# A change to a kernel

A Trainium2 kernel in raw Bass. Each change is traced through the code before it is run; then its result is given, and at the end why.

## The inputs

From the reference program:

~~~python
D_MODEL = 1024
BATCH = 1
SEQ = 256
DEPTH = 2
CHUNK = 64
Q_BLOCK = 128
N_A_LAYERS = DEPTH // 2
N_B_LAYERS = DEPTH - N_A_LAYERS
SSM_GROUP = 16
SSM_GROUPS = D_MODEL // SSM_GROUP
SSM_STATE = 64
DT_MIN = 0.001
DT_MAX = 0.1
N_HEADS = 16
QK_NOPE_DIM = 64
QK_ROPE_DIM = 32
V_HEAD_DIM = 64
Q_LORA_RANK = 256
KV_LORA_RANK = 256
ROPE_THETA = 10000.0
ATTN_SCALE = 1.0 / math.sqrt(QK_NOPE_DIM + QK_ROPE_DIM)
D_FF = ((8 * D_MODEL + 3 * 256 - 1) // (3 * 256)) * 256
EPS = 1e-6
HEAD_DIM = 64
MEM_LEN = 256
MEM_HEADS = 4
MEM_W = MEM_HEADS * HEAD_DIM
MIX_W = D_MODEL
BR_W = MIX_W - MEM_W
A_HEADS = BR_W // HEAD_DIM
B_HEADS = BR_W // (2 * HEAD_DIM)
LORA_W = 64
LORA_A = 64
N_A = DEPTH // 2
N_B = DEPTH - N_A
A_SHIFT = 3 * BR_W + LORA_W + LORA_A
A_IN = A_SHIFT + BR_W + 2 * MEM_W
B_IN = 2 * BR_W + 2 * MEM_W
NORM_EPS = 1e-6
LNX_EPS = 64e-5
_drawn_inputs = setup_inputs
def setup_inputs(seed=0):
    out = dict(first_inputs(seed))
    for name, value in second_inputs(seed + 1).items():
        if name != "x":
            out[name + "_2"] = value
    return out
def setup_inputs(seed=0):
    import zlib
    import numpy as np
    out = dict(_drawn_inputs(seed))
    spreads = {}
    factors = {'norm1_g': 7.839,
     'norm2_g': 2.709,
     's5_lam_re': 200.0,
     's5_b_glu': 8.0,
     'kv_ada_b': 3.423,
     'kv_norm_g': 8.0,
     'kv_a_norm_g': 8.0,
     'k_nope_norm_g': 8.0,
     'k_rope_norm_g': 8.0,
     'mla_q_norm_g': 8.0,
     'mla_q_nope_norm_g': 8.0,
     'mla_q_rope_norm_g': 8.0,
     'mem_norm_2': 8.0,
     'a_lnx_b_2': 22.008,
     'b_lam_k1_2': 25.53,
     'post_norm_2': 2.799,
     'a_w2_2': 8.0,
     'a_a0_2': 8.0,
     'a_a2_2': 3.308,
     'a_k_k_2': 8.0,
     'a_k_a_2': 8.0,
     'a_r_k_2': 2.908,
     'a_lnx_w_2': 8.0,
     'kv_norm_2': 8.0,
     'b_lam_q2_2': 2.921,
     'b_lam_k2_2': 32.109,
     'b_subln_2': 22.161}
    for name, (base, spread) in spreads.items():
        noise = np.random.default_rng([zlib.crc32(name.encode()), seed]).standard_normal(out[name].shape)
        drawn = base * np.exp(spread * noise) if base else spread * noise
        out[name] = __import__('jax').numpy.asarray(drawn.astype(out[name].dtype))
    for name, factor in factors.items():
        out[name] = (out[name] * factor).astype(out[name].dtype)
    return out
~~~

## The kernel

This version passes the check below. Parts that the changes do not touch are left out, as marked.

~~~python
from contextlib import ExitStack
import math
import numpy as np
import concourse.bass as bass
from concourse import mybir
F32 = mybir.dt.float32
I32 = mybir.dt.int32
ALU = mybir.AluOpType
ACT = mybir.ActivationFunctionType
AX_X = mybir.AxisListType.X
P = 128
T = 256
D = 1024
# ... lines 14 to 23 left out
H1, DN, DR, DV = 16, 64, 32, 64
DQK = DN + DR
# ... lines 26 to 36 left out
HB = 6
# ... lines 38 to 42 left out
SLOTS = 6
# ... lines 44 to 63 left out
def shape_constants():
# ... lines 65 to 95 left out
    for l in range(6):
        b = 1 << l
        hi, lo = t[None, :], row[:, None]
# ... lines 99 to 102 left out
    bias = np.zeros((P, HB, 2, T), np.float32)
# ... lines 104 to 136 left out
def blocks_kernel(nc, a, constants, out):
    ctx = ExitStack()
    with ctx:
# ... lines 140 to 156 left out
        psum = ctx.enter_context(nc.psum_tensor("psum", [P, 8, 512], F32))
        sems = {}
        def done(name):
            if name not in sems:
                sems[name] = ctx.enter_context(nc.semaphore(name))
            return sems[name]
# ... lines 163 to 169 left out
        use = {}
# ... lines 171 to 174 left out
            def step(self):
                self.n += 1
                self.last = (done(self.name), self.n)
                return done(self.name), 1
            def signals(self, name):
                made[name] = made.get(name, 0) + 1
                self.last = (done(name), made[name])
                return done(name), 1
            def empties(self, key):
                b, n = use[key]
                self.last = (emptied[b], n)
                return emptied[b], 1
        def next_bank(key, pool="a"):
            b = POOLS[pool][turns[pool] % len(POOLS[pool])]
            turns[pool] += 1
            n = bank_uses[b]
            bank_uses[b] += 1
            use[key] = (b, n + 1)
            return emptied[b], n
        def fills(key):
            return filled[use[key][0]], 1
        def filled_at(key):
            b, n = use[key]
            return filled[b], n
        def emptied_at(key):
            b, n = use[key]
            return emptied[b], n
        def bank_of(key):
            return psum[:, use[key][0], :]
# ... lines 204 to 208 left out
        ident, ones, half = con("ident"), con("ones"), con("half")
# ... lines 210 to 319 left out
        v1 = m1(2 * D).rearrange("p (b n) -> p b n", n=D)
        HEADS_AT = m1.o
        qh = m1(H1 * T).rearrange("p (h t) -> p h t", t=T)
        kh = m1(H1 * T).rearrange("p (h t) -> p h t", t=T)
        k_sq = kh[:, :, :].rearrange("p h t -> p (h t)")[:, 0:2 * H1 * DN].rearrange("p (b h n) -> p b h n", b=2, n=DN)
        q_sq = qh[:, :, :].rearrange("p h t -> p (h t)")[:, 0:2 * H1 * DQK].rearrange("p (b h n) -> p b h n", b=2, n=DQK)
        o1 = m1(KC * T).rearrange("p (k t) -> p k t", t=T)
# ... lines 327 to 333 left out
        pslots = m1(SLOTS * T).rearrange("p (i t) -> p i t", t=T)
        tslots = m1(4 * T).rearrange("p (i t) -> p i t", t=T)
        soft = m1(3 * 32).rearrange("p (m u) -> p m u", u=32)
# ... lines 337 to 395 left out
        both = f2(SLOTS * 2 * T).rearrange("p (s c t) -> p s c t", c=2, t=T)
# ... lines 397 to 403 left out
        def head(u):
            h = u // 2
            return slice(h % 2 * HD, h % 2 * HD + HD), h // 2, slice(u % 2 * P, u % 2 * P + P)
        def memory(l):
# ... lines 408 to 415 left out
                return mixT[l][r, NBR + c, t]
            return Attention(
                f"memory{l}", 2 * MW // HD, query, key, lambda u: T,
                lambda u, kb: v_mem[l][:, kb, u // 2 * HD:u // 2 * HD + HD], dst, lambda u: (u // 2 % 2 * HD, HD),
                (pslots2, tslots2, soft2))
        UPDATES = [None, ("dn", 0), ("wo1",), ("dn", 1)]
        class Attention:
            def __init__(self, name, n, query, key, keys, value, dst, width, buffers):
# ... lines 424 to 437 stand in the diff
            rows_ = w.rearrange("(k p) n -> p k n", p=P)
            for i in order or range((n_cols + 255) // 256):
                m = min(256, n_cols - 256 * i)
                weights.append((rows_[:, :, 256 * i:256 * i + m], (rows_.shape[1], m), (*name, i)))
        def swiglu_weights(l):
            wg, wu = [a[x][l].rearrange("(k p) n -> p k n", p=P) for x in ("ffn_w_gate", "ffn_w_up")]
            wd = a["ffn_w_down"][l].rearrange("(j k p) n -> j p k n", k=2, p=P)
            for j in range(NDN + 1):
# ... lines 446 to 463 left out
        for i in range(2):
            weights.append((a["mla_w_uq"][0].rearrange("(k p) n -> p k n", p=P)[:, :, i * 8 * DQK:(i + 1) * 8 * DQK],
                            (2, 8 * DQK), ("q1", i, 1, 1)))
# ... lines 467 to 479 left out
        place, turn, before = [], [], []
        for i, (_, _, key) in enumerate(weights):
# ... lines 482 to 498 left out
        def _(eng):
            pe = Program("tensor")
            def mm(dst, w, x, first=True, last=True):
                return eng.matmul(dst, w, x, start=first, stop=last)
# ... lines 503 to 506 left out
            def vector_columns(i, pool):
                eng.wait_ge(done(f"vectors{i}_landed"), 16 * VEC_LOADS[i])
                eng.wait_ge(*next_bank(("vec", i), pool))
                eng.transpose(bank_of(("vec", i))[:, 0:VEC_N[i]], rows[0:VEC_N[i], i * P:(i + 1) * P],
                              ident[0:VEC_N[i], 0:VEC_N[i]]).then_inc(*fills(("vec", i)))
# ... lines 512 to 601 left out
            def kernel_columns(i):
# ... lines 603 to 606 left out
                eng.matmul(ps, ident[0:P5, :], skip[:, i * 512:(i + 1) * 512], start=True, stop=False,
                           skip_group_check=True)
                for x in range(4):
                    last = eng.matmul(ps[:, x * P:(x + 1) * P], kern[:, 4 * i + x, :], ident, start=False, stop=True,
                                      skip_group_check=True)
# ... lines 612 to 665 left out
            def own_inputs(kh, r):
                eng.wait_ge(*next_bank(("y5", kh, r), "b"))
                for x in range(4):
                    for k4 in range(4):
                        g = 32 * kh + 8 * k4 + 2 * x + r
                        eng.matmul(y5_at(kh, r, k4, x), U[:, g, :], toep4[:, :, g, :], start=x == 0, stop=False,
                                   skip_group_check=True)
# ... lines 673 to 680 left out
            def state_outputs(b):
                eng.wait_ge(done("states_ready"), 1)
                eng.wait_ge(done("ca_ready"), 2 * (b + 1) + (BJ - 2 if b else 0))
                kh = b // 2
# ... lines 685 to 730 left out
            for i in range(2, 4):
                eng.wait_ge(*emptied_at(("gt", i)))
# ... lines 733 to 814 left out
            def attend(at, steps=None):
                def scores(u):
                    key = ("s", at.name, u)
                    eng.wait_ge(*next_bank(key))
                    ps = bank_of(key)
                    mm(ps[:, 0:at.keys(u)], at.query(u), at.key(u)).then_inc(*fills(key))
                def transposes(u):
                    key = ("pt", at.name, u)
                    eng.wait_ge(done("prob_" + at.name), u + 1)
                    eng.wait_ge(*next_bank(key, "b"))
                    ps = bank_of(key).rearrange("p (b q) -> p b q", q=P)
                    for kb in range(at.keys(u) // P):
                        last = eng.transpose(ps[:, kb, :], at.pslots[:, u % SLOTS, kb * P:(kb + 1) * P], ident)
                    last.then_inc(*fills(key))
                def values(u):
                    key = ("o", at.name, u)
                    eng.wait_ge(*emptied_at(("pt", at.name, u)))
                    eng.wait_ge(*next_bank(key, "b"))
                    ps = bank_of(key)
                    r, m = at.width(u)
                    nb = at.keys(u) // P
                    for kb in range(nb):
                        last = mm(ps[r:r + m, 0:P], at.value(u, kb), at.tslots[:, u % 4, kb * P:(kb + 1) * P],
                                  kb == 0, kb == nb - 1)
                    last.then_inc(*fills(key))
                for u in steps or range(at.n + LAG + 1):
                    if u < at.n:
                        scores(u)
                    if LAG <= u < at.n + LAG:
                        transposes(u - LAG)
                    if u > LAG:
                        values(u - LAG - 1)
# ... lines 847 to 906 left out
            for i, (name, src) in enumerate((("ckvT", "kva"), ("cqT", "cqt"))):
# ... lines 908 to 911 left out
                for b in range(2):
                    eng.wait_ge(*emptied_at((src, b)))
                    for k in range(2):
                        last = eng.transpose(ps[:, k, b, :], latent_tok[i][:, b, k * P:(k + 1) * P], ident)
                last.then_inc(*fills(name))
            eng.wait_ge(*emptied_at("ckvT"))
            for name, x, width, pool in (("kv", latent[0], 4 * P, "a"), ("q1", latent[1], 4 * DQK, "b")):
# ... lines 919 to 944 left out
            for name, x, pool in (("kT1", k_tok1, "s"), ("qT1", q_tok1, "b")):
                for b in range(2):
                    eng.wait_ge(done(name + "_ready"), b + 1)
                    for g in range(H1 // 4):
# ... lines 949 to 951 left out
                        for h in range(4):
                            last = eng.transpose(ps[0:DQK, h, :], x[:, b, 4 * g + h, :], ident)
                        last.then_inc(*fills(key))
                        if name == "kT1":
                            v_mem_part(4 * b + g)
            keep_warm(3)
            for name in ("kT1", "qT1"):
# ... lines 959 to 966 stand in the diff
            keep_warm(7)
            project("a_in", hT3, A_IN, ready=("h_scaled", 4 * KC), order=A_ORDER[0:4])
            eng.wait_ge(done("w2_landed"), 32)
            eng.wait_ge(done("tanh_ready"), 1)
            for i in range(NBR // 2):
                if i == NBR // 2 - 1:
                    project("a_in", hT3, A_IN, order=A_ORDER[4:5])
# ... lines 974 to 1134 left out
            for i in range(4):
# ... lines 1136 to 1139 left out
                for j in range(2):
                    for k in range(KC) if i > 1 else range(NBR):
                        if i == 0 and j == 0:
                            eng.wait_ge(done("mixed"), KC - NBR + k + 1)
                        last = eng.matmul(ps[:, j, :], out0[i][0][:, k, j * P:(j + 1) * P], mixT[0][:, k, :],
                                          start=(i > 1 and j == 0 and k == 0), stop=(k == (KC if i > 1 else NBR) - 1),
                                          skip_group_check=True)
# ... lines 1147 to 1237 left out
        def _(sp):
# ... lines 1239 to 1246 left out
            def load_vectors(tiles):
                for name, (tile, r, n) in VEC_AT.items():
                    if tile in tiles:
                        src, width = vector_source(name)
                        sp.dma_start(rows[r:r + n, tile * P:tile * P + width], src)\
                          .then_inc(done(f"vectors{tile}_landed"), 16)
            for dst, src in ((lam_rows[:, 0, :], a["s5_lam_re"][0].rearrange("(j r) n -> j (r n)", r=2)),
                             (lam_rows[:, 1, :], a["s5_lam_im"][0].rearrange("(j r) n -> j (r n)", r=2)),
                             (lam_rows[:, 2, 0:2], a["s5_log_dt"][0].rearrange("(j r) -> j r", r=2))):
                sp.dma_start(dst, src).then_inc(done("poles_landed"), 16)
            for m, x in enumerate(("s5_b_re", "s5_b_im")):
                sp.dma_start(raw[m * J5:(m + 1) * J5, :], a[x][0].rearrange("(j r) n q -> j (r n q)", r=2))\
                  .then_inc(done("b_landed"), 16)
            sp.wait_ge(done("rows_clear"), 1)
            load_vectors((0,))
            for m, x in enumerate(("s5_c_re", "s5_c_im")):
                dst = raw[(2 + m) * J5:(3 + m) * J5, :].rearrange("j (q r n) -> j q r n", r=2, n=N5)
                for r in range(2):
                    sp.dma_start(dst[:, :, r, :], a[x][0].rearrange("(j r) q n -> j r q n", r=2)[:, r])\
                      .then_inc(done("c_landed"), 16)
            groups = [a["norm1_g"][0], a["ada_b"][0, 0:D], a["ada_b"][0, D:2 * D], a["s5_d"][0]]
            for m, x in enumerate(groups):
                sp.dma_start(group_rows[:, m, :], x.rearrange("(g q) -> g q", q=P5)).then_inc(done("groups_landed"), 16)
            x4 = a["x"][0].rearrange("(c s) (k n) -> k c s n", s=L5, k=4)
            for k in range(4):
                sp.dma_start(xC_in[32 * k:32 * k + 32, :, :], x4[k]).then_inc(done("xc_landed"), 16)
            sp.dma_start(xN, a["x"][0].rearrange("(b p) d -> p b d", p=P)).then_inc(done("x_landed"), 16)
            load_vectors((1, 2))
            def load(i):
                if before[i] is not None:
                    key = weights[before[i]][2]
                    if key[0] == "down":
                        sp.wait_ge(done("down_used"), (NDN - 1) * key[1] + key[2] + 1)
                    else:
# ... lines 1281 to 1287 stand in the diff
            for t in range(L5 - 1):
                n = P5 * (t + 1)
                sp.dma_start(toep[P - n:P, t, :], toep[0:n, L5 - 1, :]).then_inc(done("toeplitz_landed"), 16)
            for i in range(RING):
                held = max(x for x in range(WIDE) if x % (ARING + RING) == ARING + i)
                sp.wait_ge(*ada_taken(held))
                load(i)
            for i in range(WIDE + ARING, EARLY):
                sp.wait_ge(*ada_taken(i - ARING))
                sp.dma_start(early_slots[i % ARING], ada_source[i]).then_inc(done(f"ada_beside{i % ARING}_landed"), 16)
            for i in range(RING, len(weights)):
                load(i)
            for i in range(4):
                sp.wait_ge(done("result_ready"), i + 1)
                sp.dma_start(out[0][i // 2 * P:(i // 2 + 1) * P, i % 2 * 512:i % 2 * 512 + 512],
                             out_rows[:, i // 2, i % 2 * 512:i % 2 * 512 + 512]).then_inc(done("out_written"), 16)
            sp.wait_ge(done("out_written"), 16 * 4)
        @block.vector
        def _(eng):
# ... lines 1307 to 1310 left out
            def ts(dst, x, s1, s2, op0, op1=ALU.bypass):
                return V.tensor_scalar(dst, x, s1, s2, op0, op1)
# ... lines 1313 to 1315 left out
            def ada_panel():
# ... lines 1317 to 1322 left out
                if k == 0:
                    if blk > EARLY // KC:
                        eng.wait_ge(*filled_at(("row", blk - 1)))
                    ts(acc[:, :], w, c_act[:, 0:1], None, ALU.mult).then_inc(*v.signals("ada_used"))
# ... lines 1327 to 1329 left out
            def ada_bias(blk):
                to = ADA_ORDER[blk]
                name, at = ("ada_b", 16 * to) if to < 6 else ("kv_ada_b", 0)
                dst, bias = ada[:, to * 16:to * 16 + 16], cols(name, at, 16)
                if blk < EARLY // KC:
                    eng.wait_ge(*emptied_at(("ada", blk)))
                    tt(dst, dst, bias, ALU.add).then_inc(*v.step())
# ... lines 1337 to 1358 left out
            V.reciprocal(small[:, 13, :], small[:, 12, :]).then_inc(*v.step())
# ... lines 1360 to 1365 left out
            ts(small[:, 7, :], small[:, 6, :], 1.0 / TWO_PI, ROUND, ALU.mult, ALU.add).then_inc(*v.step())
            eng.wait_ge(*v.last)
            ts(small[:, 8, :], small[:, 7, :], -ROUND, None, ALU.add).then_inc(*v.step())
# ... lines 1369 to 1375 left out
            ts(small[:, 7, :], small[:, 6, :], math.pi / 2, None, ALU.add).then_inc(*v.step())
            eng.wait_ge(*v.last)
            ts(small[:, 8, :], small[:, 7, :], math.pi, -TWO_PI, ALU.is_gt, ALU.mult).then_inc(*v.step())
# ... lines 1379 to 1392 left out
            ts(small[:, 14, :], powr[:, 1, :], -1.0, None, ALU.add).then_inc(*v.step())
# ... lines 1394 to 1461 left out
            V.reciprocal(ss[:, 0, :], ss[:, 2, :]).then_inc(*v.signals("xc_rstd"))
# ... lines 1463 to 1468 left out
            tt(skip.rearrange("q (g p) -> q g p", p=P5), grp[0:P5, 3, :].unsqueeze(2).to_broadcast([P5, G5, P5]),
               ident[0:P5, 0:P5].unsqueeze(1).to_broadcast([P5, G5, P5]), ALU.mult).then_inc(*v.signals("skip_ready"))
# ... lines 1471 to 1484 left out
            ts(step4[:, 0, 1, :], powi[:, L5, :], -1.0, None, ALU.mult).then_inc(*v.step())
# ... lines 1486 to 1536 left out
            def inverse_root(key):
                eng.wait_ge(*emptied_at(key))
                V.reciprocal(rstd, stat[:, T:2 * T]).then_inc(*v.step())
# ... lines 1540 to 1574 left out
            def attend(at, steps=None):
                for u in steps or range(at.n + LAG + 1):
                    if u < at.n:
                        key = ("s", at.name, u)
                        eng.wait_ge(*filled_at(key))
                        V.tensor_reduce(at.soft[:, 0, u:u + 1], bank_of(key)[:, 0:at.keys(u)], AX_X, ALU.max, negate=True)\
                            .then_inc(*v.signals("max_" + at.name))
                    if 1 <= u <= at.n:
                        w = u - 1
                        eng.wait_ge(*emptied_at(("s", at.name, w)))
                        V.reciprocal(at.soft[:, 2, w:w + 1], at.soft[:, 1, w:w + 1]).then_inc(*v.step())
                        eng.wait_ge(*v.last)
                        x = at.pslots[:, w % SLOTS, 0:at.keys(w)]
                        ts(x, x, at.soft[:, 2, w:w + 1], None, ALU.mult).then_inc(*v.signals("prob_" + at.name))
                    if u > LAG:
                        w = u - LAG - 1
                        eng.wait_ge(*filled_at(("o", at.name, w)))
                        ps = bank_of(("o", at.name, w))
                        r, m = at.width(w)
                        V.tensor_copy(at.dst(w), ps[r:r + m, 0:P]).then_inc(*v.empties(("o", at.name, w)))
# ... lines 1595 to 1616 left out
            for b in range(2):
                ts(angle[:, 0, b, :], con("inv_freq"), pos_f[:, b:b + 1], None, ALU.mult).then_inc(*v.step())
            ang = [angle[:, i, :, :] for i in range(3)]
            eng.wait_ge(*v.last)
            ts(ang[1], ang[0], 1.0 / TWO_PI, ROUND, ALU.mult, ALU.add).then_inc(*v.step())
            eng.wait_ge(*v.last)
            ts(ang[1], ang[1], -ROUND, None, ALU.add).then_inc(*v.step())
# ... lines 1624 to 1627 left out
            ts(ang[0], ang[0], math.pi * (1 - 1e-7), -math.pi * (1 - 1e-7), ALU.min, ALU.max).then_inc(*v.step())
            eng.wait_ge(*v.last)
            ts(ang[1], ang[0], math.pi / 2, None, ALU.add).then_inc(*v.step())
            eng.wait_ge(*v.last)
            ts(ang[2], ang[1], math.pi, -TWO_PI, ALU.is_gt, ALU.mult).then_inc(*v.step())
# ... lines 1633 to 1643 left out
            V.reciprocal(latent_ss[:, 0, :], latent_ss[:, 2, :]).then_inc(*v.signals("latent_rstd"))
# ... lines 1645 to 1665 left out
            for b in range(2):
                turn(krope_tok[:, b:b + 1, :], 1, b)
                V.tensor_copy(k_tok1[:, b, :, DN:], krope_tok[:, b:b + 1, :].to_broadcast([P, H1, DR]))\
                    .then_inc(*v.step())
            for hh in range(2):
                for b in range(2):
                    hs = slice(8 * hh, 8 * hh + 8)
                    eng.wait_ge(*emptied_at(("kv", hh, b, 1)))
                    V.tensor_reduce(head_ss[:, 0, b, hs], k_sq[:, b, hs, :], AX_X, ALU.add).then_inc(*v.step())
            eng.wait_ge(*v.last)
            ts(head_ss[:, 1, :, 0:H1], head_ss[:, 0, :, 0:H1], 1.0 / DN, EPS, ALU.mult, ALU.add)\
                .then_inc(*v.signals("k1_mean"))
            eng.wait_ge(done("k1_root"), 1)
            V.reciprocal(head_ss[:, 0, :, 0:H1], head_ss[:, 2, :, 0:H1]).then_inc(*v.step())
            for b in range(2):
                x = k_tok1[:, b, :, 0:DN]
                eng.wait_ge(*v.last)
                tt(x, x, head_ss[:, 0, b, 0:H1].unsqueeze(2).to_broadcast([P, H1, DN]), ALU.mult).then_inc(*v.step())
                eng.wait_ge(*v.last)
                tt(x, x, over_tokens(gain_rows[:, 0, 0:DN], H1), ALU.mult).then_inc(*v.signals("kT1_ready"))
            ts(gain_rows[:, 1, :], gain_rows[:, 1, :], SCALE1, None, ALU.mult).then_inc(*v.step())
            for hh in range(2):
                for b in range(2):
                    hs = slice(8 * hh, 8 * hh + 8)
                    eng.wait_ge(*emptied_at(("q1", hh, b, 1)))
                    for at, lo, hi in ((H1, 0, DN), (2 * H1, DN, DQK)):
                        V.tensor_reduce(head_ss[:, 0, b, at + 8 * hh:at + 8 * hh + 8], q_sq[:, b, hs, lo:hi], AX_X, ALU.add)\
                            .then_inc(*v.step())
            eng.wait_ge(*v.last)
            for at, n in ((H1, DN), (2 * H1, DR)):
                ts(head_ss[:, 1, :, at:at + H1], head_ss[:, 0, :, at:at + H1], 1.0 / n, EPS, ALU.mult, ALU.add)\
                    .then_inc(*v.signals("q1_mean"))
            eng.wait_ge(done("q1_root"), 1)
            V.reciprocal(head_ss[:, 0, :, H1:], head_ss[:, 2, :, H1:]).then_inc(*v.step())
            eng.wait_ge(*v.last)
            for b in range(2):
                for at, lo, hi in ((H1, 0, DN), (2 * H1, DN, DQK)):
                    x = q_tok1[:, b, :, lo:hi]
                    tt(x, x, head_ss[:, 0, b, at:at + H1].unsqueeze(2).to_broadcast([P, H1, hi - lo]), ALU.mult)\
                        .then_inc(*v.step())
                eng.wait_ge(*v.last)
                x = q_tok1[:, b, :, :]
                tt(x, x, over_tokens(gain_rows[:, 1, :], H1), ALU.mult).then_inc(*v.step())
                eng.wait_ge(*v.last)
                turn(q_tok1[:, b, :, DN:], H1, b, "qT1_ready")
            for g in range(H1 // 4):
                key = ("qT1", 1, g)
# ... lines 1713 to 1719 stand in the diff
                eng.wait_ge(*filled_at(("wo1", c // 2)))
                ps = bank_of(("wo1", c // 2)).rearrange("p (m t) -> p m t", t=T)
                stt(xT3[:, c, :], ps[:, c % 2, :], ada_cols(1, 2)[:, c:c + 1], xT3[:, c, :], ALU.mult, ALU.add)\
                    .then_inc(*(v.empties(("wo1", c // 2)) if c % 2 else v.step()))
                if c % 2:
                    eng.wait_ge(*v.last)
                    ts(raw_h[:, c, 0:T], xT3[:, c, :], g[:, c:c + 1], None, ALU.mult).then_inc(*v.signals("raw_ready1"))
# ... lines 1727 to 1731 left out
            ts(keep, cols("a_shift_mu_2", 0, 19), -1.0, 1.0, ALU.mult, ALU.add).then_inc(*v.step())
            keep_k = columns2[:, 19:25]
            ts(keep_k, cols("a_k_a_2", 0, 6), -1.0, 1.0, ALU.mult, ALU.add).then_inc(*v.step())
# ... lines 1735 to 1752 left out
            for c in range(NBR):
                ts(kk7[:, c, :], k7[:, c, :], col("a_k_k_2", c), None, ALU.mult).then_inc(*v.step())
# ... lines 1755 to 1764 left out
            for c in range(NBR):
                ts(grown7[:, c, :], a7[:, c, :], col("a_k_a_2", c), keep_k[:, c:c + 1], ALU.mult, ALU.add)\
                    .then_inc(*v.step())
            for i in range(3):
# ... lines 1769 to 1771 left out
                ts(flat(tmp7[:, 2 * i:2 * i + 2, :]), ps, 1e-12, None, ALU.max).then_inc(*v.empties(key))
# ... lines 1773 to 1775 left out
            V.reciprocal(flat(tmp7), flat(tmp7)).then_inc(*v.step())
# ... lines 1777 to 1815 left out
            for l in range(1, 6):
                for g in range(NU // 8):
                    us = slice(8 * g, 8 * g + 8)
                    pair = [(key, x) for key, x in (("lx", x7), ("ly", y7)) if not (key == "lx" and l == 5)]
# ... lines 1820 to 1834 left out
            def gated_gain(cs):
                for c in cs:
                    ts(kk_gain[:, c, :], gateT[:, c, :], col("a_lnx_w_2", c), None, ALU.mult).then_inc(*v.step())
# ... lines 1838 to 1870 left out
            ts(stat[h12, 0:T], bank_of("var7")[h12, 0:T], 1.0 / HD, LNX_EPS, ALU.mult, ALU.add).then_inc(*v.empties("var7"))
            eng.wait_ge(done("y7_root"), 1)
            V.reciprocal(rstd[h12], stat[h12, T:2 * T]).then_inc(*v.signals("y7_rstd"))
# ... lines 1874 to 1894 left out
            ts(subln, col("b_subln_2", 0), 1.0 - LAM_INIT, None, ALU.mult).then_inc(*v.step())
# ... lines 1896 to 1907 left out
            ts(minus_lam, minus_lam, -LAM_INIT, None, ALU.add).then_inc(*v.step())
            eng.wait_ge(done("alibi_landed"), 16)
            def diff_steps(steps):
                for u in steps:
# ... lines 1912 to 1925 left out
                    if 1 <= u <= ND:
# ... lines 1927 to 1929 left out
                        V.reciprocal(soft2[:, 2:4, u], sums2[:, 0:2, u]).then_inc(*v.step())
# ... lines 1931 to 1933 left out
                        ts(x[:, 0], x[:, 0], soft2[:, 2, u:u + 1], None, ALU.mult).then_inc(*v.step())
# ... lines 1935 to 1943 left out
            ts(stat[0:HB, 0:T], bank_of("sub")[0:HB, 0:T], 1.0 / P, EPS, ALU.mult, ALU.add).then_inc(*v.empties("sub"))
            eng.wait_ge(done("sub_root"), 1)
            V.reciprocal(rstd[0:HB], stat[0:HB, T:2 * T]).then_inc(*v.signals("sub_rstd"))
# ... lines 1947 to 1974 left out
        def _(eng):
            s = Program("scalar")
            def act(dst, x, f, **k):
                return eng.activation(dst, x, f, **k)
# ... lines 1979 to 1995 left out
            for h in range(2):
# ... lines 1997 to 2002 left out
                act(ct[:, :, :, qs], ps, ACT.Copy).then_inc(*s.empties(key))
# ... lines 2004 to 2010 left out
            def take_row(blk, row):
                eng.wait_ge(*filled_at(("row", blk)))
                act(row, bank_of(("row", blk)), ACT.Copy).then_inc(*s.empties(("row", blk)))
# ... lines 2014 to 2018 left out
            def take_inputs(b):
                for i in range(2):
                    for h in range(2):
# ... lines 2022 to 2024 left out
                        act(wT[b % 2][:, 4 * h:4 * h + 4, i, :], bank_of(("w", b, i, h)).rearrange("p (j n) -> p j n", n=P),
                            ACT.Copy).then_inc(*s.empties(("w", b, i, h)))
            def take_chunks(b):
                eng.wait_ge(*filled_at(("bu", b)))
                ps = bank_of(("bu", b)).rearrange("p (j i c) -> p c i j", j=BJ, i=2)
                act(BU[:, :, :, b * BJ:(b + 1) * BJ], ps[:, 0:C5 - 1], ACT.Copy).then_inc(*s.empties(("bu", b)))
# ... lines 2031 to 2044 left out
            def take_gelu_columns(i):
                key, h = ("gt", i), i // 2
                eng.wait_ge(*filled_at(key))
                act(hT[:, 4 * h * T:4 * (h + 1) * T].rearrange("p (k c t) -> p t k c", c=C5, t=L5)[:, 4 * (i % 2):4 * (i % 2) + 4],
                    bank_of(key).rearrange("p (t k c) -> p t k c", t=4, k=4), ACT.Copy).then_inc(*s.empties(key))
# ... lines 2050 to 2056 left out
            for i in range(4):
                eng.wait_ge(*filled_at(("U", i)))
                ps = bank_of(("U", i)).rearrange("p (x k c) -> p x k c", x=4, k=4)
                act(U_out[:, 4 * i:4 * i + 4], ps, ACT.Copy).then_inc(*s.empties(("U", i)))
            take_inputs(1)
            take_kernel(0)
            for i in range(4):
                eng.wait_ge(*filled_at(("xT", i)))
                ps = bank_of(("xT", i))
                act(xT[:, i * 512:(i + 1) * 512], ps, ACT.Copy).then_inc(*s.empties(("xT", i)))
# ... lines 2067 to 2092 left out
            def squares(r):
                for pair in range(4):
                    if r == 0:
                        eng.wait_ge(done("x_ready"), 2 * (pair + 1))
                    elif r >= len(UPDATES):
                        eng.wait_ge(done("post_added"), KC * (r - len(UPDATES)) + 2 * (pair + 1))
                    else:
                        key = UPDATES[r]
                        eng.wait_ge(*emptied_at((*key, pair)))
                    if r == 2:
                        act(raw_h[:, 2 * pair, 0:T], xT3[:, 2 * pair, :], ACT.Identity,
                            scale=gains[:, 2 * pair:2 * pair + 1]).then_inc(*s.signals("raw_ready0"))
# ... lines 2105 to 2126 left out
            def attend(at, steps=None):
                for u in steps or range(at.n + LAG):
                    if u < at.n:
                        eng.wait_ge(done("max_" + at.name), u + 1)
                        if u >= SLOTS:
                            eng.wait_ge(*filled_at(("pt", at.name, u - SLOTS)))
                        key = ("s", at.name, u)
                        act(at.pslots[:, u % SLOTS, 0:at.keys(u)], bank_of(key)[:, 0:at.keys(u)], ACT.Exp,
                            bias=at.soft[:, 0, u:u + 1], accum_out=at.soft[:, 1, u:u + 1]).then_inc(*s.empties(key))
                    if LAG <= u < at.n + LAG:
                        w = u - LAG
                        eng.wait_ge(*filled_at(("pt", at.name, w)))
                        ps = bank_of(("pt", at.name, w))
                        if w >= 4:
                            eng.wait_ge(*filled_at(("o", at.name, w - 4)))
                        act(at.tslots[:, w % 4, 0:at.keys(w)], ps[:, 0:at.keys(w)], ACT.Copy)\
                            .then_inc(*s.empties(("pt", at.name, w)))
# ... lines 2144 to 2157 left out
            for m, names in enumerate((("k_nope_norm_g", "k_rope_norm_g"), ("mla_q_nope_norm_g", "mla_q_rope_norm_g"))):
                for name, lo, hi in zip(names, (0, DN), (DN, DQK)):
                    x = a[name] if m == 0 else a[name][0]
                    eng.dma_start(gain_rows[:, m, lo:hi], x.partition_broadcast(P)).then_inc(done("gain_rows_landed"), 16)
# ... lines 2162 to 2189 left out
            def memory_kv(l):
                for dst, key, scale in ((k_mem[l], ("k_mem", l, 0), HD ** -0.5), (v_mem[l], ("v_mem", l, 0), 1.0)):
                    eng.wait_ge(*filled_at(key))
                    act(flat(dst), bank_of(key), ACT.Copy, scale=scale).then_inc(*s.empties(key))
# ... lines 2194 to 2200 left out
            for hh in range(2):
                for b in range(2):
                    for n in range(2):
                        key, hs = ("kv", hh, b, n), slice(8 * hh + 4 * n, 8 * hh + 4 * n + 4)
# ... lines 2205 to 2207 left out
                        act(k_tok1[:, b, hs, 0:DN], ps[:, :, 0:DN], ACT.Copy).then_inc(*s.step())
                        act(v1[:, b, :].rearrange("p (h n) -> p h n", n=DV)[:, hs, :], ps[:, :, DN:], ACT.Copy)\
                            .then_inc(*s.empties(key))
            for hh in range(2):
                for b in range(2):
                    for n in range(2):
                        key, hs = ("q1", hh, b, n), slice(8 * hh + 4 * n, 8 * hh + 4 * n + 4)
                        eng.wait_ge(*filled_at(key))
                        ps = bank_of(key)[:, 0:4 * DQK].rearrange("p (h n) -> p h n", n=DQK)
                        act(q_sq[:, b, hs, :], ps, ACT.Square).then_inc(*s.step())
                        act(q_tok1[:, b, hs, :], ps, ACT.Copy).then_inc(*s.empties(key))
                if hh == 0:
                    eng.wait_ge(done("k1_mean"), 1)
                    act(head_ss[:, 2, :, 0:H1], head_ss[:, 1, :, 0:H1], ACT.Sqrt).then_inc(*s.signals("k1_root"))
            eng.wait_ge(done("q1_mean"), 2)
            act(head_ss[:, 2, :, H1:], head_ss[:, 1, :, H1:], ACT.Sqrt).then_inc(*s.signals("q1_root"))
            eng.wait_ge(*filled_at(("k_mem", 1, 0)))
            act(flat(k_mem[1]), bank_of(("k_mem", 1, 0)), ACT.Copy, scale=HD ** -0.5).then_inc(*s.empties(("k_mem", 1, 0)))
            for x, at in ((qh, CONST_HIDDEN), (kh, CONST_HIDDEN + T)):
                eng.dma_start(x[DQK:DQK + 2], constants[0:2, at:at + T].unsqueeze(1).to_broadcast([2, H1, T]))\
                   .then_inc(done("hidden_landed"), 16)
            for b in range(2):
                for g in range(H1 // 4):
                    key = ("kT1", b, g)
                    eng.wait_ge(*filled_at(key))
                    ps = bank_of(key).rearrange("p (h t) -> p h t", t=P)
                    act(kh[0:DQK, 4 * g:4 * g + 4, b * P:(b + 1) * P], ps[0:DQK], ACT.Copy).then_inc(*s.empties(key))
            for g in range(H1 // 4):
                key = ("qT1", 0, g)
                eng.wait_ge(*filled_at(key))
                ps = bank_of(key).rearrange("p (h t) -> p h t", t=P)
# ... lines 2239 to 2245 stand in the diff
            swiglu(1)
            squares(3)
            for r, x in ((0, "a_w2_2"), (64, "a_a2_2")):
                eng.dma_start(w2a2[r:r + 64, :], a[x][0]).then_inc(done("w2_landed"), 16)
            eng.dma_start(masks7, constants[:, CONST_MASK:CONST_ALIBI]).then_inc(done("masks7_landed"), 16)
            root(("ms", 4))
            eng.wait_ge(done("shift_clear"), 1)
# ... lines 2253 to 2274 left out
            for i in range(NBR // 2):
                for key, bias, dst in ((("decay", i), "a_w0_2", sig7), (("rate", i), "a_a0_2", a7)):
                    eng.wait_ge(*filled_at(key))
                    ps = bank_of(key).rearrange("p (m t) -> p m t", t=T)
                    for m in range(2):
                        act(dst[:, 2 * i + m, :], ps[:, m, :], ACT.Sigmoid, bias=col(bias, 2 * i + m))\
# ... lines 2281 to 2287 left out
            act(flat(grow7), flat(cum7), ACT.Exp, scale=math.exp(-0.5)).then_inc(*s.signals("exp7"))
            eng.wait_ge(*s.last)
            act(flat(cum7), flat(cum7), ACT.Exp, scale=-math.exp(-0.5)).then_inc(*s.signals("exp7"))
            act(flat(at7), flat(at7), ACT.Exp, scale=-math.exp(-0.5)).then_inc(*s.signals("exp7"))
            shift_panels(A_ORDER[8:10])
            for i in A_ORDER[10:]:
                eng.wait_ge(*filled_at(("a_in", i)))
                for c in (2 * i, 2 * i + 1):
                    if c in (25, 26):
                        ps = bank_of(("a_in", i))[:, c % 2 * T:(c % 2 + 1) * T]
                        act(q_mem[:, c - 25, :], ps, ACT.Copy).then_inc(*(s.empties(("a_in", i)) if c % 2 else s.step()))
                    elif c < A_IN // P:
                        gate(c)
            for name, dst in (("b_tok", b_tok), ("k_tok", k_tok), ("v_tok", v_tok)):
                for g in range(3):
# ... lines 2303 to 2305 left out
                    act(flat(dst[:, 8 * g:8 * g + 8, :]), ps, ACT.Copy).then_inc(*s.empties(key))
            for l in range(1, 6):
                for g in range(3):
# ... lines 2309 to 2311 left out
                    act(flat(lt_t7[:, 8 * g:8 * g + 8, :]), ps, ACT.Copy).then_inc(*s.empties(key))
            for c in range(NCR):
                for name, dst in (("rhs", rhs7), ("sa", sa7)):
                    eng.wait_ge(*filled_at((name, c)))
                    ps = bank_of((name, c))
                    act(flat(dst), ps[:, 0:NBR * CR], ACT.Copy).then_inc(*s.empties((name, c)))
# ... lines 2318 to 2320 left out
                act(yT7[:, :, c * CR:(c + 1) * CR], ps, ACT.Copy).then_inc(*s.empties(("y7", c)))
# ... lines 2322 to 2328 left out
            def output(l):
                for i in range(4):
# ... lines 2331 to 2334 left out
                    act(flat(yP[:, 2 * i:2 * i + 2, :]), ps, ACT.Copy).then_inc(*s.empties(key))
                root(("ms_out", l))
            output(0)
            for pair in range(4):
                eng.wait_ge(done("post_added"), 2 * (pair + 1))
# ... lines 2340 to 2349 left out
            act(flat(kT[:, 4:6, :]), bank_of(("k_sh", 2)), ACT.Copy).then_inc(*s.empties(("k_sh", 2)))
            for i in range(3):
                eng.wait_ge(*filled_at(("v_sh", i)))
                ps = bank_of(("v_sh", i)).rearrange("p (b n) -> p b n", n=256)
                act(v_sh[:, :, i * 256:(i + 1) * 256], ps, ACT.Copy).then_inc(*s.empties(("v_sh", i)))
            def take_panel(i):
# ... lines 2356 to 2359 left out
                act(flat(dst), bank_of(key), ACT.Copy).then_inc(*s.empties(key))
# ... lines 2361 to 2364 left out
            act(columns2[:, 34:36], ps[:, 0:2], ACT.Exp).then_inc(*s.empties("lam2"))
            def diff_steps(steps):
                for u in steps:
# ... lines 2368 to 2373 left out
                    if LAG <= u < ND + LAG:
# ... lines 2375 to 2380 left out
                        act(tslots2[:, w % 4, 0:n], ps[:, 0:n], ACT.Copy).then_inc(*s.empties(("dpt", w)))
# ... lines 2382 to 2405 left out
            for i in range(4):
# ... lines 2407 to 2410 left out
                for b in range(2):
                    at = (2 * i + b) % 4 * 256
                    act(row_sq[:, at:at + 256], ps[:, b * 256:(b + 1) * 256], ACT.Square,
                        accum_out=row_ss[:, b, i:i + 1]).then_inc(*s.signals("row_squares"))
            eng.wait_ge(done("row_sums"), 1)
            act(row_rms[:, 1, :], row_rms[:, 0, :], ACT.Sqrt, bias=eps_column, scale=1.0 / D).then_inc(*s.signals("row_root"))
# ... lines 2417 to 2459 left out
~~~

## The check

Each version is built for the chip and then run in the instruction-level simulator with its race detector on. The run must end, and the outputs must be finite and agree with the reference within bounds. A version can fail by a data race, a semaphore race, a deadlock, NaN or inf, wrong values, a read of memory that it has not written, or a refusal by the build. The simulator fills memory that was never written with NaN and refuses most reads of bytes that still belong to an earlier tile.

## Change 1, to the kernel above

~~~diff
--- before.py
+++ after.py
@@ -424,14 +424,9 @@
                 self.pslots, self.tslots, self.soft = buffers
                 self.name, self.n, self.query, self.key, self.keys = name, n, query, key, keys
                 self.value, self.dst, self.width = value, dst, width
-        mla = Attention(
-            "mla", 2 * H1,
-            lambda u: qh[0:DQK + 2, u // 2, (u % 2) * P:(u % 2 + 1) * P],
-            lambda u: kh[0:DQK + 2, u // 2, 0:P * (u % 2 + 1)],
-            lambda u: P * (u % 2 + 1),
-            lambda u, kb: v1[:, kb, (u // 2) * DV:(u // 2 + 1) * DV],
-            lambda u: o1[(u // 2 % 2) * DV:(u // 2 % 2 + 1) * DV, u // 4, (u % 2) * P:(u % 2 + 1) * P],
-            lambda u: ((u // 2 % 2) * DV, DV), (pslots, tslots, soft))
+        HEAD_LAG = 2
+        head_p = pslots.rearrange("p i t -> p (i t)").rearrange("p (i t) -> p i t", t=3 * P)
+        head_t = tslots.rearrange("p i t -> p (i t)")[:, 0:6 * P].rearrange("p (i t) -> p i t", t=3 * P)
         taken = [0]
         weights = []
         def in_columns(name, w, n_cols, order=None):
@@ -959,8 +954,33 @@
                 for g in range(H1 // 4):
                     eng.wait_ge(*emptied_at((name, 1, g)))
             eng.wait_ge(done("hidden_landed"), 32)
-            attend(mla)
-            eng.wait_ge(*emptied_at(("o", "mla", mla.n - 1)))
+            for t in range(H1 + HEAD_LAG + 1):
+                if t < H1:
+                    eng.wait_ge(*next_bank(("s1", t)))
+                    ps = bank_of(("s1", t))
+                    mm(ps[:, 0:P], qh[0:DQK + 2, t, 0:P], kh[0:DQK + 2, t, 0:P])
+                    mm(ps[:, P:3 * P], qh[0:DQK + 2, t, P:T], kh[0:DQK + 2, t, :]).then_inc(*fills(("s1", t)))
+                if HEAD_LAG <= t < H1 + HEAD_LAG:
+                    h = t - HEAD_LAG
+                    eng.wait_ge(done("prob_mla"), 2 * h + 2)
+                    eng.wait_ge(*next_bank(("pt1", h), "b"))
+                    ps = bank_of(("pt1", h)).rearrange("p (x q) -> p x q", q=P)
+                    for x in range(3):
+                        last = eng.transpose(ps[:, x, :], head_p[:, h % 4, x * P:(x + 1) * P], ident)
+                    last.then_inc(*fills(("pt1", h)))
+                if t > HEAD_LAG:
+                    h = t - HEAD_LAG - 1
+                    r = slice(h % 2 * DV, h % 2 * DV + DV)
+                    eng.wait_ge(*emptied_at(("pt1", h)))
+                    if h % 2 == 0:
+                        eng.wait_ge(*next_bank(("o1", h // 2), "b"))
+                    ps = bank_of(("o1", h // 2))
+                    eng.matmul(ps[r, 0:T], v1[:, 0, h * DV:(h + 1) * DV], head_t[:, h % 2, 0:T],
+                               start=True, stop=False, skip_group_check=True)
+                    last = eng.matmul(ps[r, P:T], v1[:, 1, h * DV:(h + 1) * DV], head_t[:, h % 2, T:3 * P],
+                                      start=False, stop=True, skip_group_check=True)
+                    last.then_inc(*(fills(("o1", h // 2)) if h % 2 else pe.signals("even_values")))
+            eng.wait_ge(*emptied_at(("o1", H1 // 2 - 1)))
             project("wo1", o1, D)
             swiglu(1, 3 * KC, lambda j: None)
             mean_square(("ms", 4), KC, sq3, "squares", lambda k: 4 * 3 + k // 2 + 1)
@@ -1281,7 +1301,7 @@
                         sp.wait_ge(*filled_at(key))
                 if place[i] >= RING:
                     key = weights[i][2]
-                    sp.wait_ge(*filled_at(("gt", 3) if key[1] == 0 else ("s", "mla", mla.n - 1)))
+                    sp.wait_ge(*filled_at(("gt", 3) if key[1] == 0 else ("s1", H1 - 1)))
                 sp.dma_start(slot(i), weights[i][0]).then_inc(panel_landed[place[i]], 16)
             for i in range(2):
                 sp.wait_ge(*emptied_at(("kernT", i)))
@@ -1713,7 +1733,25 @@
                 eng.wait_ge(*filled_at(key))
                 ps = bank_of(key).rearrange("p (h t) -> p h t", t=P)
                 V.tensor_copy(qh[0:DQK, 4 * g:4 * g + 4, P:2 * P], ps[0:DQK]).then_inc(*v.empties(key))
-            attend(mla)
+            for t in range(H1 + HEAD_LAG + 1):
+                if t < H1:
+                    eng.wait_ge(*filled_at(("s1", t)))
+                    ps = bank_of(("s1", t))
+                    for u, lo, hi in ((2 * t, 0, P), (2 * t + 1, P, 3 * P)):
+                        V.tensor_reduce(soft[:, 0, u:u + 1], ps[:, lo:hi], AX_X, ALU.max, negate=True)\
+                            .then_inc(*v.signals("max_mla"))
+                if 1 <= t <= H1:
+                    h = t - 1
+                    eng.wait_ge(*emptied_at(("s1", h)))
+                    V.reciprocal(soft[:, 2, 2 * h:2 * h + 2], soft[:, 1, 2 * h:2 * h + 2]).then_inc(*v.step())
+                    eng.wait_ge(*v.last)
+                    for u, lo, hi in ((2 * h, 0, P), (2 * h + 1, P, 3 * P)):
+                        x = head_p[:, h % 4, lo:hi]
+                        ts(x, x, soft[:, 2, u:u + 1], None, ALU.mult).then_inc(*v.signals("prob_mla"))
+                if t > HEAD_LAG and (t - HEAD_LAG - 1) % 2:
+                    pair = (t - HEAD_LAG - 1) // 2
+                    eng.wait_ge(*filled_at(("o1", pair)))
+                    V.tensor_copy(o1[:, pair, :], bank_of(("o1", pair))[:, 0:T]).then_inc(*v.empties(("o1", pair)))
             g = modulation(0, 1, 4, cols("norm2_g", KC, KC))
             V.tensor_copy(raw_h[:, :, T], ada_cols(1, 3)).then_inc(*v.signals("raw_shift"))
             for c in range(KC):
@@ -2239,7 +2277,20 @@
                 act(qh[0:DQK, 4 * g:4 * g + 4, 0:P], ps[0:DQK], ACT.Copy).then_inc(*s.empties(key))
             eng.wait_ge(*filled_at(("v_mem", 1, 0)))
             act(flat(v_mem[1]), bank_of(("v_mem", 1, 0)), ACT.Copy).then_inc(*s.empties(("v_mem", 1, 0)))
-            attend(mla)
+            for t in range(H1 + HEAD_LAG):
+                if t < H1:
+                    if t >= 4:
+                        eng.wait_ge(*filled_at(("pt1", t - 4)))
+                    for u, lo, hi in ((2 * t, 0, P), (2 * t + 1, P, 3 * P)):
+                        eng.wait_ge(done("max_mla"), 2 * t + 2)
+                        act(head_p[:, t % 4, lo:hi], bank_of(("s1", t))[:, lo:hi], ACT.Exp, bias=soft[:, 0, u:u + 1],
+                            accum_out=soft[:, 1, u:u + 1]).then_inc(*(s.empties(("s1", t)) if lo else s.step()))
+                if t >= HEAD_LAG:
+                    h = t - HEAD_LAG
+                    eng.wait_ge(*filled_at(("pt1", h)))
+                    if h >= 2:
+                        eng.wait_ge(*(filled_at(("o1", h // 2 - 1)) if h % 2 else (done("even_values"), h // 2)))
+                    act(head_t[:, h % 2, :], bank_of(("pt1", h))[:, 0:3 * P], ACT.Copy).then_inc(*s.empties(("pt1", h)))
             squares(2)
             root(("ms", 3))
             shift(hT3, 1, 3, 3 * KC)
~~~

### Trace

1. Hunks in order.
 - Setup: removes the `mla` Attention object. Adds `HEAD_LAG = 2`, `head_p` (view of `pslots`) and `head_t` (view of `tslots`).
 - Tensor: replaces `attend(mla)` by a per-head loop with banks `("s1", t)`, `("pt1", h)`, `("o1", pair)` and semaphore `even_values`. The tail wait becomes `("o1", 7)`.
 - SP: the weight load into late slots waits on `("s1", 15)` instead of the last mla score.
 - Vector: per-head maxima, reciprocals, scaling, and a copy of a pair's 256 columns into `o1`.
 - Scalar: two exponentials per head into `head_p`, one copy of 384 columns into `head_t`.

2. Views. `pslots` has `SLOTS * T` = 1536 elements, which gives 1536/384 = 4 slots, matching `% 4`. `tslots` has 1024 elements; 0:768 gives 2 slots of 384, matching `% 2`. No space is added. `soft` holds u up to 31, and 2t+1 ends at 31.

3. Scores. `ps[:, 0:P]` and `ps[:, P:3 * P]` fill 384 fp32 columns, 1536 bytes, inside one 2 KiB bank. Does the second matmul, which starts a new group, spoil the first product? The Trainium skill's PSUM page says that such a start clears the written bits over bank and quadrants but not the data. The first product was one complete matmul, so nothing accumulates on it later. The operands are query block 0 with key block 0 and query block 1 with both key blocks, the old `mla` pairs for u = 2t and 2t+1, hidden rows included.

4. Score bank handover. Scalar waits `max_mla >= 2t + 2`. Vector raises it twice per head: t=0 gives 2, t=7 gives 16, t=15 gives 32. So both vector reads of the bank are finished before the first exponential, and the two engines never share that bank. The first exponential takes `s.step()`, the second (`lo` = 128) takes `s.empties`, so the bank gets one increment per use, as `next_bank` counts. ScalarE is a strict FIFO, so the second one's completion covers `soft[:, 1, 2t]` too.

5. Vector scaling. For head h it waits `emptied_at(("s1", h))`, takes the reciprocal of columns 2h:2h+2, waits `v.last`, then scales columns 0:128 and 128:384 of slot h%4. `prob_mla` reaches 2h+2: 2 for h=0, 16 for h=7, 32 for h=15. Tensor waits for exactly `2 * h + 2`. The same-engine read of the reciprocal has its semaphore wait.

6. Reuse of `head_p`. At t=4 Scalar overwrites slot 0 after `filled_at(("pt1", 0))`, which is on the last of three transposes and itself follows `prob_mla >= 2`. That orders both the vector write and the tensor reads. At t=15 the wait is for pt1(11), again slot 3. Closed.

7. Reuse of `head_t`, only two slots deep. Is head h-2's read always finished? For h=2 the wait is `even_values >= 1`, raised by head 0's last matmul. For h=3 it is `filled_at(("o1", 0))`, raised by head 1. For h=8: `even_values >= 4`, raised by heads 0, 2, 4, 6, so head 6 is done. For h=15: `("o1", 6)`, filled by head 13. Each index matches.

8. Values. The transposed blocks are x=0: keys 0, queries 0; x=1: keys 0, queries 1; x=2: keys 1, queries 1. `head_t[:, h % 2, 0:T]` with value block 0 therefore writes all 256 output columns, and `T:3 * P` with value block 1 adds to 128:256. Those bits were set by the first matmul, so `start=False` accumulates there. Columns 0:128 need only key block 0. The sums are the old ones.

9. Two heads in one o1 bank. Could the odd head's `start=True` clear the even head's open group? Even heads use partitions 0–63, odd ones 64–127, separate quadrants; the even head is also already complete when the odd one starts. Vector reads only after the odd head's fill, and matmuls complete in program order, so the even half is complete. Bank increments: one fill and one empty per pair. No collision arises while the bank stays open, since nobody else reads it.

10. Result layout. `o1[:, pair, :]` takes partition half h%2, plane h//2 and 256 query columns, equal to the removed `dst`. Pair copies occur at t=4, 6, …, 18; at t=18 h=15 and pair=7. Tensor and Vector both run t=0..18; Scalar runs t=0..17, its last copy being h=15. All sixteen heads finish.

11. Deadlock. Tensor at t=4: scores 4; pt1(2) needs `prob_mla` 6, given by Vector at t=3 after Scalar's exponentials of head 2; values(1) need Scalar's copy of head 1, done in its t=3. Scalar at t=4 needs pt1(0), pt1(2) and `even_values` 1, all from Tensor at t≤4 and before anything that needs this Scalar copy. Vector at t=4 waits o1(0) only after its scaling of head 3. In pool "b" one `pt1` allocation falls between opening and completing an o1 pair. The pool list is left out; two banks or more are enough: with two, pt1(3) reuses o1(0)'s bank at t=5, after head 1 filled it at t=4. At t=18 only values(15) remain. No cycle is found.

12. Before the loop. The waits on `("kT1"/"qT1", 1, g)` and `hidden_landed` remain ahead of the first score. Does reading query block 1 in the first step outrun a writer? Those waits cover Vector's block 1 copies. Block 0 was read first by the old loop as well, but its protection comes through bank reuse: with a "b" pool of at most four banks, each block 0 bank was waited empty before its later transposes. That pool size is not printed; the change removes no wait here.

13. SP hunk. The guarded slots follow scores, and `filled_at(("s1", 15))` is on the last matmul reading `qh` and `kh`. Tensor completion order covers earlier heads. The fill count is monotone per bank, and the tensor program that assigns these keys precedes SP's.

14. After the loop. The wait on `("o1", 7)` precedes `project("wo1", ...)`; Vector being a FIFO covers pairs 0–6. It also follows all reads of `head_p` and `head_t`. Every printed bank reuse in the loop uses counted banks. The new semaphore name goes through `pe.signals`, which creates it; hardware limits are not approached by one addition as far as printed.

15. Weighing. No fault was followed to a failure. The riskiest new access is Scalar's overwrite of the two-slot `head_t`, closed by `filled_at(("o1", h // 2 - 1)) if h % 2 else (done("even_values"), h // 2)`. Remaining doubt lies in the unprinted pool sizes. The forecast is a pass.

Verdict before the run: it passes the check (chance of passing: 87 in 100).

### Result

The version passed the check. It also gave the right result on a Trainium2 chip.

## Why change 1 passed

A near version failed with a data race:

~~~text
PsumBankConflict: PSUM bank conflict (core 0): Activation READ(psum) and the earlier DVE READ(psum) both use PSUM bank 0, partitions 0-31, and nothing orders them: the earlier instruction is DVE instruction #397 and engine Activation is only synchronized with DVE instructions through #396.
Prior Instruction I-6679 : DVE TensorReduce out=[dt.float32@arena_set+28855:[[30168, 128], [1, 1]]] in=[dt.float32@psum_set+128:[[4096, 128], [1, 256]]] op=AluOpType.max axis=AxisListType.X negate=True  update:S[max_mla]++1
[cut]
~~~

From that version to this one:

~~~diff
--- before.py
+++ after.py
@@ -2283,5 +2283,5 @@
                         eng.wait_ge(*filled_at(("pt1", t - 4)))
                     for u, lo, hi in ((2 * t, 0, P), (2 * t + 1, P, 3 * P)):
-                        eng.wait_ge(done("max_mla"), u + 1)
+                        eng.wait_ge(done("max_mla"), 2 * t + 2)
                         act(head_p[:, t % 4, lo:hi], bank_of(("s1", t))[:, lo:hi], ACT.Exp, bias=soft[:, 0, u:u + 1],
                             accum_out=soft[:, 1, u:u + 1]).then_inc(*(s.empties(("s1", t)) if lo else s.step()))
~~~

The easiest place to break is the score bank that two query blocks now share. Vector reads it twice per head, with `V.tensor_reduce(soft[:, 0, u:u + 1], ps[:, lo:hi], ...)` over columns 0:128 and then 128:384, and each read raises `max_mla` by one. Scalar's exponentials read the same bank. The wait `eng.wait_ge(done("max_mla"), 2 * t + 2)` holds even the first exponential until both reductions are complete: 2 for t=0, 32 for t=15.

The near version waited for `u + 1`. For the lower block that is 2t+1, which only the first reduction has to meet, so the second may still be reading. The message fits: the earlier access is DVE #397, an unordered `TensorReduce` of 256 columns from offset 128, while Activation is synchronized only through #396. The Activation instruction's own text is cut, so naming it as the lower block's exponential is likely.

The removed `attend` could use `u + 1` safely because each u had its own bank key, with one reduction per bank.

The rule is by bank and partitions, not by column. The message applies it to two reads. The Trainium skill's PSUM page likewise says that Scalar and Vector reads of one bank and quadrant at once raise `PSUM_COLLISION`, even at disjoint columns. The near version on a chip: not run.

The trace in hindsight. The forecast was right. Step 4 decided it: it counted two increments per head and saw that both reductions end before the first exponential, which is exactly what the near version lacks. Steps 7 to 9 close the two-slot `head_t` and the shared output bank. 

Step 15 ranked the `head_t` overwrite as riskiest, while the near version's run shows the score bank of step 4 failing.

Step 11 did not see the "b" pool's size and argued from two banks upward. Step 12 supposed at most four banks in that pool to cover block 0 of `qh`. Step 14 did not sum semaphores. The pass settles that this build, with its real pools, finds no race or deadlock in the simulator; it does not confirm the supposed pool size.

To carry over. When a change packs results that had a PSUM bank each into one bank, check that the second engine's first access waits for all of the first engine's accesses to that bank, not just for the one on its own columns.
